# A change to a kernel

A Trainium2 kernel in raw Bass. Each change is traced through the code before it is run; then its result is given, and at the end why.

## The inputs

From the reference program:

~~~python
D_MODEL = 1024
BATCH = 1
SEQ = 256
DEPTH = 1
DEC_BATCH = 1
DEC_SEQ = 512
PAST_LEN = 128
GRID_W = 64
D_MIX = D_MODEL
D_ATTN = D_MIX // 2
D_CONV = D_MIX - D_ATTN
HEAD_DIM = 64
N_HEADS = D_ATTN // HEAD_DIM
NA_ROWS_MAX = 8
NA_COLS = 16
CONV_WIDTH = 31
N_GROUPS = 4
EXPERTS_PER_GROUP = 8
N_EXPERTS = N_GROUPS * EXPERTS_PER_GROUP
TOP_K = 2
D_EXPERT = D_MODEL // 2
MOE_BLOCK = 128
EPS = 1e-6
D_IN = 3 * D_ATTN + 2 * D_CONV
kernel_name = 'hymba_natten_conformer_hmoe_encoder'
_drawn_inputs = setup_inputs
def setup_inputs(seed: int = 0) -> dict:
    key = jax.random.key(seed)
    ks = jax.random.split(key, 24)
    f32 = jnp.float32
    nrm = lambda k, s, sc: jax.random.normal(k, s, f32) * sc
    return {
        'x_prompt': nrm(ks[0], (BATCH, SEQ, D_MODEL), 1.0),
        'x_sample': nrm(ks[1], (DEC_BATCH, DEC_SEQ, D_MODEL), 1.0),
        'norm1_g': 1.0 + nrm(ks[2], (DEPTH, D_MODEL), 0.02),
        'w_in': nrm(ks[3], (DEPTH, D_MODEL, D_IN), D_MODEL ** -0.5),
        'rpb': nrm(ks[4], (DEPTH, N_HEADS, 2 * NA_ROWS_MAX - 1, 2 * NA_COLS - 1), 0.1),
        'attn_out_g': 1.0 + nrm(ks[5], (DEPTH, D_ATTN), 0.02),
        'conv_w': nrm(ks[6], (DEPTH, CONV_WIDTH, D_CONV), CONV_WIDTH ** -0.5),
        'conv_b': nrm(ks[7], (DEPTH, D_CONV), 0.02),
        'conv_ln_g': 1.0 + nrm(ks[8], (DEPTH, D_CONV), 0.02),
        'conv_ln_b': nrm(ks[9], (DEPTH, D_CONV), 0.02),
        'conv_out_g': 1.0 + nrm(ks[10], (DEPTH, D_CONV), 0.02),
        'w_out': nrm(ks[11], (DEPTH, D_MIX, D_MODEL), D_MIX ** -0.5),
        'norm2_g': 1.0 + nrm(ks[12], (DEPTH, D_MODEL), 0.02),
        'w_group': nrm(ks[13], (DEPTH, D_MODEL, N_GROUPS), D_MODEL ** -0.5),
        'b_group': nrm(ks[14], (DEPTH, N_GROUPS), 0.01),
        'w_expert': nrm(ks[15], (DEPTH, N_GROUPS, D_MODEL, EXPERTS_PER_GROUP), D_MODEL ** -0.5),
        'b_expert': nrm(ks[16], (DEPTH, N_GROUPS, EXPERTS_PER_GROUP), 0.01),
        'w_e_gate': nrm(ks[17], (DEPTH, N_EXPERTS, D_MODEL, D_EXPERT), D_MODEL ** -0.5),
        'w_e_up': nrm(ks[18], (DEPTH, N_EXPERTS, D_MODEL, D_EXPERT), D_MODEL ** -0.5),
        'w_e_down': nrm(ks[19], (DEPTH, N_EXPERTS, D_EXPERT, D_MODEL), D_EXPERT ** -0.5),
        'final_g': 1.0 + nrm(ks[20], (D_MODEL,), 0.02),
    }
def setup_inputs(seed=0):
    import zlib
    import numpy as np
    out = dict(_drawn_inputs(seed))
    spreads = {}
    factors = {'conv_ln_g': 2.76,
     'conv_out_g': 2.671,
     'b_group': 15.766,
     'b_expert': 15.764,
     'final_g': 8.711,
     'attn_out_g': 4.898,
     'conv_ln_b': 5.516,
     'norm2_g': 3.916}
    for name, (base, spread) in spreads.items():
        noise = np.random.default_rng([zlib.crc32(name.encode()), seed]).standard_normal(out[name].shape)
        drawn = base * np.exp(spread * noise) if base else spread * noise
        out[name] = __import__('jax').numpy.asarray(drawn.astype(out[name].dtype))
    for name, factor in factors.items():
        out[name] = (out[name] * factor).astype(out[name].dtype)
    return out
~~~

## The kernel

This version passes the check below. Parts that the changes do not touch are left out, as marked.

~~~python
from contextlib import ExitStack
import numpy as np
import concourse.bass as bass
from concourse import mybir
ALU = mybir.AluOpType
ACT = mybir.ActivationFunctionType
F32 = mybir.dt.float32
I32 = mybir.dt.int32
U32 = mybir.dt.uint32
AX = mybir.AxisListType
P = 128
D = 1024
KD = D // P
GRID = 64
LS, LP = 512, 256
T = LS + LP
NT = T // P
NTS = LS // P
RS, RP = LS // GRID, LP // GRID
H, DH = 8, 64
DA = H * DH
JC = (D - DA) // P
TAPS = 31
HALO = TAPS // 2
EPS = 1e-6
NEG = -1e30
G, EG = 4, 8
E = G * EG
F = 512
KF = F // P
BLK = 64
MAXB = 2 * T // BLK + E
XROWS = -(-(MAXB + 1) * BLK // P) * P
ZERO_TILES = -(-XROWS // P // 8)
NR = G + E
MAXN = T // BLK
RPBW = 127
RPBROWS = 15
VARIANTS = [(RS, 16, 0, 0, 32), (RS, 16, 16, 8, 32), (RS, 16, 48, 32, 32), (RP, 32, 0, 0, 64), (RP, 32, 32, 0, 64)]
NV = len(VARIANTS)
VARIANT_OF = [0, 1, 1, 2, 3, 4]
KEYS_AT = [0, 64, 192, 256, LS, LS]
VALUES_AT = [(0, 2), (1, 3), (3, 5), (4, 6), (7, 8), (7, 8)]
STRIP_ROWS = [2 * v[0] - 1 for v in VARIANTS]
STRIP_SIZE = [v[1] * n * v[4] for v, n in zip(VARIANTS, STRIP_ROWS)]
STRIP_AT = [sum(STRIP_SIZE[:i]) for i in range(NV)]
STRIPS = sum(STRIP_SIZE)
V_N1, V_CW, V_CB, V_LG, V_LB, V_GO = 0, KD, KD + JC * TAPS, KD + JC * TAPS + JC, KD + JC * TAPS + 2 * JC, KD + JC * TAPS + 3 * JC
NVEC = V_GO + KD
CHUNKS = [("conv", 0), ("v", 0), ("v", 1), ("qk", 0), ("conv", 1), ("qk", 1), ("conv", 2), ("qk", 2), ("qk", 3), ("conv", 3)]
WBUFS = 3
OUT_CHUNKS = 4
def chunk_columns(kind, i):
    if kind == "conv":
        return 3 * DA + P * i, 3 * DA + (D - DA) + P * i
    if kind == "qk":
        return P * i, DA + P * i
    return 2 * DA + 2 * P * i, 2 * DA + 2 * P * i + P
def plan():
    order, att, taps, left, qk_done = [], 0, [], NATT, 0
    for c, (kind, i) in enumerate(CHUNKS):
        for g in range(NT if kind == "v" else 4):
            for half in range(2):
                order.append(("win", c, g, half))
                if att < min(NATT, 12 * qk_done):
                    order.append(("att", att))
                    att += 1
                for _ in range(3 if kind == "v" or g < 2 else 2):
                    if taps:
                        order.append(("tap", *taps.pop(0)))
# ... lines 71 to 82 left out
NATT = H * NT + 2
ORDER = plan()
def accumulation_groups():
    at, n = {}, 0
    for c, (kind, _) in enumerate(CHUNKS):
        for g in range(NT if kind == "v" else 4):
            at[c, g] = n
            n += 1
    return at
GROUP_AT = accumulation_groups()
RAW_AFTER = {3: (0, 1), 5: (2, 3), 7: (4,), 8: (5,), 9: (6,), 10: (7,)}
def taken_out():
    out, copies = {}, 0
    for (c, g), n in GROUP_AT.items():
        kind, i = CHUNKS[c]
        if kind == "conv":
            out[n] = ("sig" if g % 2 else "z", 2 * i + g // 2 + 1)
        else:
            copies += 1
            out[n] = ("copy", copies)
    return out
TAKEN_OUT = taken_out()
def copies_after(kind, i):
    c = CHUNKS.index((kind, i))
    return TAKEN_OUT[GROUP_AT[c, (NT if kind == "v" else 4) - 1]][1]
def arrivals():
    at, count = [], [0] * WBUFS
    for c in range(len(CHUNKS) + OUT_CHUNKS):
        count[c % WBUFS] += 32 if c < len(CHUNKS) else 16
        at.append(count[c % WBUFS])
    return at
WIN_TARGET = arrivals()
def encoder(nc, x_prompt, x_sample, w_in, rpb, vectors, w_out, norm2, router_w, router_b,
            w_gate, w_up, w_down, final_g, y_prompt, y_sample):
    strips = nc.dram_tensor("strips", (H, STRIPS), F32, kind="Internal").ap()
    rows = nc.dram_tensor("rows", (XROWS, D), F32, kind="Internal").ap()
    def rows_of(x_p, x_s, t):
        if t < NTS:
            n = P // RS
            return x_s[0].rearrange("(r c) d -> c r d", c=GRID)[n * t:n * t + n]
        n = P // RP
        return x_p[0].rearrange("(r c) d -> c r d", c=GRID)[n * (t - NTS):n * (t - NTS) + n]
    with ExitStack() as ctx:
        def sb(name, shape, dt=F32):
            return ctx.enter_context(nc.sbuf_tensor(name, shape, dt))
        def sem(name):
            return ctx.enter_context(nc.semaphore(name))
        ring = sb("ring", [P, 2, (2 * KD * F + KF * D)])
        slot0, slot1 = ring[:, 0, :], ring[:, 1, :]
        hT = slot1[:, 0:KD * T].rearrange("p (k n) -> p k n", k=KD)
        mT = hT
        wst = slot1[:, KD * T:].rearrange("p (b k n) -> p b k n", b=WBUFS, k=KD)
        qT = slot0[:, 0:4 * T].rearrange("p (j n) -> p j n", j=4)
        kT = slot0[:, 4 * T:8 * T].rearrange("p (j n) -> p j n", j=4)
        vals = slot0[:, 8 * T:8 * T + 9 * DA].rearrange("p (j n) -> p j n", j=9)
        mask = slot0[:, 8 * T + 9 * DA:8 * T + 9 * DA + NV * 256].rearrange("p (v n) -> p v n", v=NV)
        gate_w = [ring[:, s, 0:KD * F].rearrange("p (k f) -> p k f", k=KD) for s in range(2)]
        up_w = [ring[:, s, KD * F:2 * KD * F].rearrange("p (k f) -> p k f", k=KD) for s in range(2)]
        down_w = [ring[:, s, 2 * KD * F:].rearrange("p (k d) -> p k d", k=KF) for s in range(2)]
        gath = slot0[:, 0:4 * D].rearrange("p (b j d) -> p b j d", b=2, j=2)
        x = sb("x", [P, NT, D])
        ZW = HALO + LS + HALO + LP + HALO
        CW = ZW - 2 * HALO
        mid = sb("mid", [P, 2 * ZW + 2 * CW + JC * T + 4 * NV * 256])
        zpad = mid[:, 0:2 * ZW].rearrange("p (b n) -> p b n", b=2)
        conv = mid[:, 2 * ZW:2 * ZW + 2 * CW].rearrange("p (b n) -> p b n", b=2)
        o = 2 * ZW + 2 * CW
        conv_out = mid[:, o:o + JC * T].rearrange("p (j n) -> p j n", j=JC)
        zn = mid[:, o:o + NT * 512].rearrange("p (t n) -> p t n", t=NT)
        o += JC * T
        raw = mid[:, o:o + 2 * NV * 256].rearrange("p (b v n) -> p b v n", b=2, v=NV)
        bias = mid[:, o + 2 * NV * 256:].rearrange("p (b v n) -> p b v n", b=2, v=NV)
        h2 = mid[:, 0:NT * D].rearrange("p (t d) -> p t d", t=NT)
        h2T = mid[:, NT * D:NT * D + 2 * D].rearrange("p (b k n) -> p b k n", b=2, k=KD)
        xb = mid[0:BLK, 0:D]
        xT = mid[:, D:D + KD * BLK].rearrange("p (k n) -> p k n", k=KD)
        sG = mid[64:128, 2 * D:2 * D + F]
        hb = mid[0:BLK, 2 * D + F:2 * D + 2 * F]
        hbT = mid[:, 3 * D:3 * D + KF * BLK].rearrange("p (k n) -> p k n", k=KF)
        yb = mid[:, 3 * D + 512:4 * D]
        attn = sb("attn", [P, NT, DA])
        fin_g = attn[:, 0:2, :].rearrange("p a b -> p (a b)")
        scr = sb("scr", [P, 3 * D])
        xs = scr[:, 0:2 * D].rearrange("p (b d) -> p b d", b=2)
        junk = scr[:, 2 * D:3 * D]
        neg_s = scr[:, 0:512].rearrange("p (b n) -> p b n", b=2)
        prob = scr[:, 512:1024].rearrange("p (b n) -> p b n", b=2)
        probT = scr[:, 1024:1536].rearrange("p (b n) -> p b n", b=2)
        sig = scr[:, 1536:2048]
        sq = scr[:, 0:1024].rearrange("p (b n) -> p b n", b=2)
        n2 = sb("n2", [P, D])
        zeros = sb("zeros", [P, D])
        vec = sb("vec", [P, NVEC])
        wr = sb("wr", [P, KD, NR])
        br = sb("br", [P, NR])
        ident = sb("ident", [P, P])
        tri = sb("tri", [P, P])
        ones = sb("ones", [P, P])
        w8 = sb("w8", [P, EG])
        w4 = sb("w4", [P, G])
        thr = sb("thr", [P, MAXN - 1])
        half_neg = sb("half_neg", [P, NT])
        ss1 = sb("ss1", [P, NT]); r1 = sb("r1", [P, NT])
        ssa = sb("ssa", [P, NT]); ra = sb("ra", [P, NT])
        ssc = sb("ssc", [P, NT]); rc = sb("rc", [P, NT])
        ss2 = sb("ss2", [P, NT]); r2 = sb("r2", [P, NT])
        ssf = sb("ssf", [P, NT]); rf = sb("rf", [P, NT])
        bst = sb("bst", [P, NT, 6]); mv = sb("mv", [P, NT, 2]); rl = sb("rl", [P, NT])
        nmax = sb("nmax", [P, 2]); rsum = sb("rsum", [P, 2, NT]); rinv = sb("rinv", [P, 2, NT])
        lg = sb("lg", [P, NT, NR])
        g1 = sb("g1", [P, NT]); gd = sb("gd", [P, NT, G]); ge = sb("ge", [P, NT, G])
        gpi = sb("gpi", [P, NT]); gp = sb("gp", [P, NT])
        t4 = sb("t4", [P, NT, G]); t1 = sb("t1", [P, NT]); ohg = sb("ohg", [P, NT, G])
        es = sb("es", [P, NT, EG]); es2 = sb("es2", [P, NT, EG])
        m1 = sb("m1", [P, NT]); m2 = sb("m2", [P, NT]); t8 = sb("t8", [P, NT, EG])
        oh = sb("oh", [P, 2, NT, EG])
        dd = sb("dd", [P, NT]); ex = sb("ex", [P, NT]); gate1 = sb("gate1", [P, NT]); gate2 = sb("gate2", [P, NT])
        o = (NT + 2) * D
        el = mid[:, o:o + NT * E].rearrange("p (t g e) -> p t g e", t=NT, g=G)
        sel = mid[:, o + NT * E:o + 3 * NT * E].rearrange("p (j t e) -> p j t e", j=2, t=NT)
        both = mid[:, o + 3 * NT * E:o + 4 * NT * E].rearrange("p (t e) -> p t e", t=NT)
        pos = mid[:, o + 4 * NT * E:o + 5 * NT * E].rearrange("p (t e) -> p t e", t=NT)
        posd = mid[:, o + 5 * NT * E:o + 6 * NT * E].rearrange("p (t e) -> p t e", t=NT)
        cmpb = mid[:, o + 6 * NT * E:o + 6 * NT * E + E * (MAXN - 1)].rearrange("p (e n) -> p e n", e=E)
        cnt = sb("cnt", [P, E]); nblk = sb("nblk", [P, E])
        onesr = sb("onesr", [P, E]); endb = sb("endb", [P, E]); st64 = sb("st64", [P, E])
        destf = sb("destf", [P, 2, NT])
        dest = sb("dest", [P, 2, NT], U32)
        table = sb("table", [1, 3 * E], I32)
        ps = ctx.enter_context(nc.psum_tensor("ps", [P, 8, 512], F32))
        x_in = [sem(f"x_in{t}") for t in range(NT)]
        vec_in, small_in, n2_in, fin_in = sem("vec_in"), sem("small_in"), sem("n2_in"), sem("fin_in")
        win_in = [sem(f"win_in{b}") for b in range(WBUFS)]
        strip_out, raw_in = sem("strip_out"), [sem("raw_in0"), sem("raw_in1")]
        zero_out = sem("zero_out")
        consts = sem("consts")
        sq1, root1, xs_ready, xps, h_ready = sem("sq1"), sem("root1"), sem("xs_ready"), sem("xps"), sem("h_ready")
        win_done = sem("win_done")
        copy_done = sem("copy_done")
        sig_ready, z_done, conv_done = sem("sig_ready"), sem("z_done"), sem("conv_done")
        bias_ready, zeros_ready, ssc_ready = sem("bias_ready"), sem("zeros_ready"), sem("ssc_ready")
        s_done, neg_done, exp_done, pt_done, ptc_done, o_done, attn_done = (
            sem("s_done"), sem("neg_done"), sem("exp_done"), sem("pt_done"), sem("ptc_done"), sem("o_done"), sem("attn_done"))
        dch = sem("dch")
        pch = sem("pch")
        ct_done, stat_done, rootl, zn_ready, zt_done, silu_done, sq_ready, ssc_done, ssa_done, rootc, roota = (
            sem("ct_done"), sem("stat_done"), sem("rootl"), sem("zn_ready"), sem("zt_done"), sem("silu_done"),
            sem("sq_ready"), sem("ssc_done"), sem("ssa_done"), sem("rootc"), sem("roota"))
        at_done, mta_done = sem("at_done"), sem("mta_done")
        wout_scaled, wout_done, x2_done = sem("wout_scaled"), sem("wout_done"), sem("x2_done")
        sq2, root2, h2_ready, h2t_done, h2t_ready, lg_done = (
            sem("sq2"), sem("root2"), sem("h2_ready"), sem("h2t_done"), sem("h2t_ready"), sem("lg_done"))
        gd_ready, ge_ready, both_ready, rank_done, dd_ready, ex_ready, dest_ready, table_ready = (
            sem("gd_ready"), sem("ge_ready"), sem("both_ready"), sem("rank_done"), sem("dd_ready"), sem("ex_ready"),
            sem("dest_ready"), sem("table_ready"))
        scattered = sem("scattered")
        gu_in = [[sem(f"gu_in{s}{q}") for q in range(2)] for s in range(2)]
        dn_in = [[sem(f"dn_in{s}{q}") for q in range(2)] for s in range(2)]
        xb_in, xt_ps, xt_ready, gu_done, sg_ready, hb_ready, ht_ps, ht_ready, y_done, y_evac, y_out = (
            sem("xb_in"), sem("xt_ps"), sem("xt_ready"), sem("gu_done"), sem("sg_ready"), sem("hb_ready"),
            sem("ht_ps"), sem("ht_ready"), sem("y_done"), sem("y_evac"), sem("y_out"))
        pe_passed, pool_passed = sem("pe_passed"), sem("pool_passed")
        gath_in = [sem("gath_in0"), sem("gath_in1")]
        xf_done, sqf, rootf, fin_done, out_done = sem("xf_done"), sem("sqf"), sem("rootf"), sem("fin_done"), sem("out_done")
        block = ctx.enter_context(nc.Block())
        def columns(g):
            return g % 2, (slice(0, LS) if g < 2 else slice(LS, T)), (LS if g < 2 else LP)
        def scale_w_out(pool, n):
            c = len(CHUNKS) + n
            pool.wait_ge(win_in[c % WBUFS], WIN_TARGET[c])
            w = wst[:, c % WBUFS, :, :]
            nc.gpsimd.tensor_tensor(w, w, vec[:, V_GO:V_GO + KD].unsqueeze(2).to_broadcast([P, KD, 2 * P]),
                                    ALU.mult).then_inc(wout_scaled, 1)
        def logits(pe, t):
            pe.wait_ge(h2t_ready, t + 1)
            for k in range(KD):
                mm = pe.matmul(ps[:, 6, t * NR:(t + 1) * NR], h2T[:, t % 2, k, :], wr[:, k, :],
                               start=(k == 0), stop=(k == KD - 1))
            mm.then_inc(lg_done, 1)
        @block.sync
        def _(sp):
            def load_win(c):
                b = c % WBUFS
                if c >= WBUFS:
                    last = c - WBUFS
                    sp.wait_ge(win_done, GROUP_AT[last, (NT if CHUNKS[last][0] == "v" else 4) - 1] + 1)
                for sub, col in enumerate(chunk_columns(*CHUNKS[c])):
                    sp.dma_start(wst[:, b, :, sub * P:(sub + 1) * P],
                                 w_in[0, :, col:col + P].rearrange("(k p) n -> p k n", p=P)).then_inc(win_in[b], 16)
            def load_raw(h):
                for v, (R, nq, q0, k0, nk) in enumerate(VARIANTS):
                    src = bass.AP(strips.tensor, h * STRIPS + STRIP_AT[v] + (R - 1) * nk,
                                  [[STRIP_ROWS[v] * nk, nq], [-nk, R], [1, R * nk]])
                    sp.dma_start(raw[:, h % 2, v, :], src).then_inc(raw_in[h % 2], 16)
            for t in range(NT):
                sp.dma_start(x[:, t, :], rows_of(x_prompt, x_sample, t)).then_inc(x_in[t], 16)
                if t == 0:
                    sp.dma_start(vec[:], vectors).then_inc(vec_in, 16)
                if t == 2:
                    load_win(0)
            sp.dma_start(wr[:], router_w.rearrange("p (k n) -> p k n", k=KD)).then_inc(small_in, 16)
            sp.dma_start(br[:], bass.AP(router_b.tensor, 0, [[0, P], [1, NR]])).then_inc(small_in, 16)
            sp.dma_start(n2[:], bass.AP(norm2.tensor, 0, [[0, P], [1, D]])).then_inc(n2_in, 16)
            load_win(1)
            load_win(2)
            def heads_after(c):
                for h in RAW_AFTER.get(c, ()):
                    if h == 0:
                        sp.wait_ge(strip_out, 16 * H * NV)
                    if h >= 2:
                        sp.wait_ge(bias_ready, h - 1)
                    load_raw(h)
            for c in range(WBUFS, len(CHUNKS)):
                load_win(c)
                heads_after(c)
            for n in range(OUT_CHUNKS):
                c = len(CHUNKS) + n
                if n < WBUFS:
                    last = c - WBUFS
                    sp.wait_ge(win_done, GROUP_AT[last, 3] + 1)
                else:
                    sp.wait_ge(wout_done, NT * (n - WBUFS + 1))
                sp.dma_start(wst[:, c % WBUFS, :, :], w_out[0, :, 2 * P * n:2 * P * (n + 1)].rearrange(
                    "(k p) n -> p k n", p=P)).then_inc(win_in[c % WBUFS], 16)
                heads_after(c)
            def load_expert(e, s, gu_wait, dn_wait):
                if gu_wait is not None:
                    sp.wait_ge(gu_done, gu_wait)
                for q in range(2):
                    ks = slice(q * KD // 2, (q + 1) * KD // 2)
                    sp.dma_start(gate_w[s][:, ks, :], w_gate[0, bass.ds(e, 1)].rearrange(
                        "e (p k) f -> p (e k) f", p=P)[:, ks, :]).then_inc(gu_in[s][q], 16)
                    sp.dma_start(up_w[s][:, ks, :], w_up[0, bass.ds(e, 1)].rearrange(
                        "e (p k) f -> p (e k) f", p=P)[:, ks, :]).then_inc(gu_in[s][q], 16)
                if dn_wait is not None:
                    sp.wait_ge(y_done, dn_wait)
                for q in range(2):
                    ks = slice(q * KF // 2, (q + 1) * KF // 2)
                    sp.dma_start(down_w[s][:, ks, :], w_down[0, bass.ds(e, 1)].rearrange(
                        "e (p k) d -> p (e k) d", p=P)[:, ks, :]).then_inc(dn_in[s][q], 16)
            sp.wait_ge(o_done, H * NT)
            load_expert(0, 0, None, None)
            sp.wait_ge(wout_done, NT * OUT_CHUNKS)
            load_expert(1, 1, None, None)
            sp.wait_ge(table_ready, 1)
            with sp.Fori(1, E // 2) as i:
                for s in range(2):
                    end = sp.value_load(table[0:1, bass.ds(2 * i + (2 * E - 2 + s), 1)], min_val=1, max_val=MAXB)
                    load_expert(2 * i + s, s, end, end)
            sp.dma_start(fin_g, bass.AP(final_g.tensor, 0, [[0, P], [1, D]])).then_inc(fin_in, 16)
            for t in range(NT):
                sp.wait_ge(fin_done, t + 1)
                sp.dma_start(rows_of(y_prompt, y_sample, t), x[:, t, :]).then_inc(out_done, 16)
            sp.wait_ge(out_done, 16 * NT)
        @block.gpsimd
        def _(pool):
            n_link = [0]
            def link(ins):
                n_link[0] += 1
                ins.then_inc(pch, 1)
                pool.wait_ge(pch, n_link[0])
            link(nc.gpsimd.memset(ident[:], 0.0))
# ... lines 345 to 353 left out
            nc.gpsimd.iota(w4[:], [[-1, G]], base=G, channel_multiplier=0,
                           allow_small_or_imprecise_dtypes=True).then_inc(consts, 1)
            nc.gpsimd.iota(thr[:], [[BLK, MAXN - 1]], base=BLK, channel_multiplier=0,
                           allow_small_or_imprecise_dtypes=True).then_inc(consts, 1)
            nc.gpsimd.memset(onesr[:], 1.0).then_inc(consts, 1)
            def root(out, in_, scale, ready, n):
                link(nc.gpsimd.tensor_scalar(out, in_, scale, EPS, ALU.mult, ALU.add))
                nc.gpsimd.tensor_tensor(out, out, half_neg[:, 0:n], ALU.pow).then_inc(ready, 1)
# ... lines 362 to 365 left out
            link(nc.gpsimd.memset(mask[:], 0.0))
            for v, (R, nq, q0, k0, nk) in enumerate(VARIANTS):
                lo = mask[:, v, 0:(48 - k0) * R] if k0 + nk > 48 else mask[:, v, :]
                n = min(nk, 48 - k0)
# ... lines 370 to 378 left out
            for h in range(H):
                b = h % 2
                pool.wait_ge(raw_in[b], 16 * NV * (h // 2 + 1))
                if h >= 2:
                    pool.wait_ge(neg_done, NT * (h - 1))
# ... lines 384 to 400 left out
            for t in range(NT):
                pool.wait_ge(silu_done, JC * (t + 1))
                if t >= 2:
                    pool.wait_ge(ssc_done, t - 1)
# ... lines 405 to 416 left out
            for t in range(NT):
                for j in range(2):
                    pool.indirect_dma_start(
                        out=rows, out_offset=bass.IndirectOffsetOnAxis(ap=dest[:, j, t:t + 1], axis=0),
                        in_=h2[:, t, :], in_offset=None).then_inc(scattered, 16)
            pool.wait_ge(scattered, 16 * 2 * NT)
            pool.wait_ge(table_ready, 1)
            total = pool.value_load(table[0:1, 3 * E - 1:3 * E], min_val=E, max_val=MAXB)
            def load_rows(b):
                pool.dma_start(xb, rows[bass.ds(b * BLK, BLK), :]).then_inc(xb_in, 16)
            load_rows(0)
            with pool.Fori(0, total) as b:
                pool.wait_ge(xt_ps, b + 1)
                load_rows(b + 1)
                pool.wait_ge(y_evac, 2 * b + 3)
                pool.dma_start(rows[bass.ds(b * BLK, BLK), :].rearrange("p (h c) -> h p c", h=2), yb).then_inc(y_out, 16)
            pool.wait_ge(y_out, 16 * total)
            pool.wait_ge(xb_in, 16 * total + 16)
            pool.sem_inc(pool_passed, 1)
            for t in range(NT):
                if t >= 2:
                    pool.wait_ge(xf_done, t - 1)
                for j in range(2):
                    pool.indirect_dma_start(
                        out=gath[:, t % 2, j, :], out_offset=None, in_=rows,
                        in_offset=bass.IndirectOffsetOnAxis(ap=dest[:, j, t:t + 1], axis=0)).then_inc(gath_in[t % 2], 16)
                if t >= 1:
                    pool.wait_ge(sqf, t)
# ... lines 445 to 448 left out
        def _(pe):
# ... lines 450 to 477 left out
            def scores(u):
                h, t = divmod(u, NT)
                p0 = (h % 2) * DH
                if t == 0:
                    pe.wait_ge(copy_done, copies_after("qk", h // 2))
                if u >= 2:
                    pe.wait_ge(neg_done, u - 1)
                pe.matmul(ps[:, 2 + u % 2, 0:256], qT[p0:p0 + DH, h // 2, t * P:(t + 1) * P],
                          kT[p0:p0 + DH, h // 2, KEYS_AT[t]:KEYS_AT[t] + 256], start=True, stop=True).then_inc(s_done, 1)
            def turn(u):
                pe.wait_ge(exp_done, u + 1)
                if u >= 2:
                    pe.wait_ge(ptc_done, u - 1)
                for c in range(2):
                    mm = pe.transpose(ps[:, 4 + u % 2, c * P:(c + 1) * P], prob[:, u % 2, c * P:(c + 1) * P], ident[:])
                mm.then_inc(pt_done, 1)
            def values(u):
                h, t = divmod(u, NT)
                pe.wait_ge(ptc_done, u + 1)
                if u == 0:
                    pe.wait_ge(copy_done, copies_after("v", 1))
                if t == 0 and h >= 2:
                    pe.wait_ge(attn_done, h - 1)
                for c in range(2):
                    mm = pe.matmul(ps[:, 6 + h % 2, t * DH:(t + 1) * DH], probT[:, u % 2, c * P:(c + 1) * P],
                                   vals[:, VALUES_AT[t][c], h * DH:(h + 1) * DH], start=(c == 0), stop=(c == 1))
                mm.then_inc(o_done, 1)
            for what, *a in ORDER:
                if what == "win":
                    win(*a)
                elif what == "att":
# ... lines 509 to 513 left out
                    if k >= 2:
                        values(k - 2)
            pe.wait_ge(conv_done, JC)
            pe.wait_ge(copy_done, copies_after("qk", 3))
            pe.wait_ge(ptc_done, H * NT)
# ... lines 519 to 530 left out
            for t in range(NT):
                pe.wait_ge(zn_ready, t + 1)
                if t >= 2:
                    pe.wait_ge(silu_done, JC * (t - 1))
                for j in range(JC):
                    mm = pe.transpose(ps[:, 6 + t % 2, j * P:(j + 1) * P], zn[:, t, j * P:(j + 1) * P], ident[:])
# ... lines 537 to 544 left out
            for n in range(OUT_CHUNKS):
                c = len(CHUNKS) + n
                pe.wait_ge(wout_scaled, n + 1)
                for t in range(NT):
# ... lines 549 to 551 left out
                    for k in range(KD):
                        part = k // JC
                        mm = pe.matmul(ps[:, 2 + g % 2, part * 2 * P:(part + 1) * 2 * P], mT[:, k, t * P:(t + 1) * P],
                                       wst[:, c % WBUFS, k, :], start=(k % JC == 0), stop=(k % JC == JC - 1))
                    mm.then_inc(wout_done, 1)
            pe.wait_ge(x2_done, OUT_CHUNKS * NT)
            for t in range(NT):
                pe.wait_ge(h2_ready, t + 1)
                if t >= 2:
                    pe.wait_ge(h2t_ready, t - 1)
# ... lines 562 to 568 left out
            pe.wait_ge(both_ready, 1)
            for t in range(NT):
                for q in range(t + 1):
                    pe.matmul(ps[:, 0, t * E:(t + 1) * E], tri[:] if q == t else ones[:], both[:, q, :],
                              start=(q == 0), stop=(q == t))
            for t in range(NT):
                mm = pe.matmul(ps[:, 1, 0:E], ones[:], both[:, t, :], start=(t == 0), stop=(t == NT - 1))
            mm.then_inc(rank_done, 1)
            def turn_rows():
                for k in range(KD):
                    mm = pe.transpose(ps[:, 4, k * BLK:(k + 1) * BLK], xb[:, k:D:KD], ident[0:BLK, 0:BLK])
                mm.then_inc(xt_ps, 1)
            def expert_block(b, s, gu_target, dn_target):
                pe.wait_ge(xt_ready, b + 1)
                for k in range(KD):
                    if k % (KD // 2) == 0:
                        pe.wait_ge(gu_in[s][k // (KD // 2)], gu_target)
                    pe.matmul(ps[0:BLK, 0, :], xT[:, k, :], gate_w[s][:, k, :], start=(k == 0), stop=(k == KD - 1))
                    mm = pe.matmul(ps[BLK:2 * BLK, 1, :], xT[:, k, :], up_w[s][:, k, :],
                                   start=(k == 0), stop=(k == KD - 1))
                mm.then_inc(gu_done, 1)
                pe.wait_ge(xb_in, 16 * b + 32)
                pe.sem_inc(pe_passed, 1)
                turn_rows()
                pe.wait_ge(hb_ready, b + 1)
                pe.sem_inc(pe_passed, 1)
                for k in range(KF):
                    mm = pe.transpose(ps[:, 5, k * BLK:(k + 1) * BLK], hb[:, k:F:KF], ident[0:BLK, 0:BLK])
                mm.then_inc(ht_ps, 1)
                pe.wait_ge(ht_ready, b + 1)
                pe.wait_ge(y_evac, 2 * b + 1)
                for k in range(KF):
                    if k % (KF // 2) == 0:
                        pe.wait_ge(dn_in[s][k // (KF // 2)], dn_target)
                    pe.matmul(ps[0:BLK, 2, :], hbT[:, k, :], down_w[s][:, k, 0:512], start=(k == 0), stop=(k == KF - 1))
                    mm = pe.matmul(ps[BLK:2 * BLK, 3, :], hbT[:, k, :], down_w[s][:, k, 512:1024],
                                   start=(k == 0), stop=(k == KF - 1))
                mm.then_inc(y_done, 1)
            pe.wait_ge(table_ready, 1)
            pe.wait_ge(xb_in, 16)
            turn_rows()
            with pe.Fori(0, E // 2) as i:
                for s in range(2):
                    n = pe.value_load(table[0:1, bass.ds(2 * i + s, 1)], min_val=1, max_val=MAXN)
                    first = pe.value_load(table[0:1, bass.ds(2 * i + (E + s), 1)], min_val=0, max_val=MAXB - 1)
                    with pe.Fori(0, n) as j:
                        expert_block(first + j, s, 32 * i + 32, 16 * i + 16)
        @block.scalar
        def _(act):
            for h in range(H):
                for v, (R, nq, q0, k0, nk) in enumerate(VARIANTS):
                    first_row = RPBROWS // 2 - (R - 1)
                    src = bass.AP(rpb.tensor, (h * RPBROWS + first_row) * RPBW + RPBW // 2 + k0 - q0,
                                  [[RPBW, STRIP_ROWS[v]], [-1, nq], [1, nk]])
                    dst = strips[h, STRIP_AT[v]:STRIP_AT[v] + STRIP_SIZE[v]].rearrange(
                        "(c r k) -> r c k", c=nq, r=STRIP_ROWS[v])
                    act.dma_start(dst, src).then_inc(strip_out, 16)
                if h < NT:
                    act.wait_ge(x_in[h], 16)
# ... lines 628 to 630 left out
            def win(c, g, half):
# ... lines 632 to 636 left out
                if kind == "conv":
# ... lines 638 to 641 left out
                    nc.scalar.activation(sig[:, 0:size], ps[:, 1, 0:size], ACT.Sigmoid).then_inc(sig_ready, 1)
                elif kind == "qk":
                    sub, cols, size = columns(g)
                    nc.scalar.activation((kT if sub else qT)[:, i, cols], ps[:, n % 2, 0:size], ACT.Copy,
                                         scale=1.0 if sub else DH ** -0.5).then_inc(copy_done, 1)
                else:
                    cs = slice(2 * P * i, 2 * P * (i + 1))
                    src = ps[:, n % 2, 0:2 * P]
                    dst = vals[:, 2 * g, cs] if g < NTS else vals[:, 3 + g, cs]
# ... lines 651 to 655 left out
            def exponentials(u):
                h, t = divmod(u, NT)
                act.wait_ge(neg_done, u + 1)
                if u >= 2:
                    act.wait_ge(pt_done, u - 1)
                if t == 0 and h >= 2:
                    act.wait_ge(attn_done, h - 1)
                nc.scalar.activation(prob[:, u % 2, :], neg_s[:, u % 2, :], ACT.Exp, scale=-1.0,
                                     bias=nmax[:, u % 2:u % 2 + 1],
                                     accum_out=rsum[:, h % 2, t:t + 1]).then_inc(exp_done, 1)
            def turned(u):
                act.wait_ge(pt_done, u + 1)
                if u >= 2:
                    act.wait_ge(o_done, u - 1)
                nc.scalar.activation(probT[:, u % 2, :], ps[:, 4 + u % 2, 0:256], ACT.Copy).then_inc(ptc_done, 1)
# ... lines 671 to 685 left out
            for t in range(NT):
                act.wait_ge(at_done, t + 1)
                nc.scalar.activation(mT[:, 0:JC, t * P:(t + 1) * P],
                                     ps[:, 6 + t % 2, :].rearrange("p (j n) -> p j n", j=JC), ACT.Copy).then_inc(mta_done, 1)
            for t in range(NT):
                act.wait_ge(zt_done, t + 1)
# ... lines 692 to 712 left out
            total = act.value_load(table[0:1, 3 * E - 1:3 * E], min_val=E, max_val=MAXB)
            def expert_block(b, first):
                act.wait_ge(gu_done, b + 1)
                nc.scalar.activation(sG, ps[0:BLK, 0, :], ACT.Silu).then_inc(sg_ready, 1)
                act.wait_ge(ht_ps, b + 1)
                nc.scalar.activation(hbT.rearrange("p k n -> p (k n)"), ps[:, 5, 0:KF * BLK], ACT.Copy).then_inc(ht_ready, 1)
                act.wait_ge(y_done, b + 1)
                if not first:
                    act.wait_ge(y_out, 16 * b)
                nc.scalar.activation(yb[0:BLK, :], ps[0:BLK, 2, :], ACT.Copy).then_inc(y_evac, 1)
            expert_block(0, True)
            with act.Fori(1, total) as b:
# ... lines 725 to 731 left out
        def _(dve):
            n_link = [0]
            def link(ins):
                n_link[0] += 1
                ins.then_inc(dch, 1)
                dve.wait_ge(dch, n_link[0])
# ... lines 738 to 741 left out
            for t in range(NT + 1):
                if t < NT:
                    dve.wait_ge(root1, t + 1)
                    if t >= 2:
                        dve.wait_ge(xps, t - 1)
                    nc.vector.tensor_scalar(xs[:, t % 2, :], x[:, t, :], r1[:, t:t + 1], None, ALU.mult).then_inc(xs_ready, 1)
                if t >= 1:
                    q = t - 1
# ... lines 750 to 754 left out
            def glu(c, g, half):
                kind, i = CHUNKS[c]
                if kind != "conv" or g % 2 == 0 or half == 0:
                    return
                m = 2 * i + g // 2
                dve.wait_ge(sig_ready, m + 1)
                at, R, n = (HALO, RS, LS) if g < 2 else (HALO + LS + HALO, RP, LP)
                nc.vector.tensor_tensor(zpad[:, i % 2, at:at + n].rearrange("p (r c) -> p c r", c=GRID),
                                        ps[:, 0, 0:n].rearrange("p (c r) -> p c r", r=R),
                                        sig[:, 0:n].rearrange("p (c r) -> p c r", r=R), ALU.mult).then_inc(z_done, 1)
                dve.wait_ge(z_done, m + 1)
# ... lines 766 to 781 left out
            def shifted(u):
                h, t = divmod(u, NT)
                dve.wait_ge(s_done, u + 1)
                if t == 0:
                    dve.wait_ge(bias_ready, h + 1)
                if u >= 2:
                    dve.wait_ge(exp_done, u - 1)
                nc.vector.tensor_tensor_reduce(out=neg_s[:, u % 2, :], in0=ps[:, 2 + u % 2, 0:256],
                                               in1=bias[:, h % 2, VARIANT_OF[t], :], scale=-1.0, scalar=3e38,
                                               op0=ALU.add, op1=ALU.min,
                                               accum_out=nmax[:, u % 2:u % 2 + 1]).then_inc(neg_done, 1)
            def head_out(h):
                dve.wait_ge(o_done, NT * (h + 1))
                link(nc.vector.reciprocal(rinv[:, h % 2, :], rsum[:, h % 2, :]))
                nc.vector.tensor_tensor(attn[:, :, h * DH:(h + 1) * DH],
                                        ps[:, 6 + h % 2, 0:NT * DH].rearrange("p (t d) -> p t d", t=NT),
                                        rinv[:, h % 2, :].unsqueeze(2).to_broadcast([P, NT, DH]),
                                        ALU.mult).then_inc(attn_done, 1)
# ... lines 800 to 822 left out
            for n in range(OUT_CHUNKS):
                for t in range(NT):
                    g = n * NT + t
                    dve.wait_ge(wout_done, g + 1)
                    xn = x[:, t, 2 * P * n:2 * P * (n + 1)]
                    link(nc.vector.scalar_tensor_tensor(xn, ps[:, 2 + g % 2, 0:2 * P], ra[:, t:t + 1], xn, ALU.mult, ALU.add))
# ... lines 829 to 831 left out
            for t in range(NT):
                dve.wait_ge(root2, t + 1)
                nc.vector.scalar_tensor_tensor(h2[:, t, :], x[:, t, :], r2[:, t:t + 1], n2[:],
                                               ALU.mult, ALU.mult).then_inc(h2_ready, 1)
            dve.wait_ge(lg_done, NT)
            dve.wait_ge(small_in, 32)
            V = nc.vector
            def over(a, n):
                return a.unsqueeze(2).to_broadcast([P, NT, n])
            def same(a, shape):
                return a.unsqueeze(1).to_broadcast([P, NT, shape])
            def first_max(onehot, values, top, order, tmp, n):
                link(V.tensor_reduce(top, values, AX.X, ALU.max))
                link(V.tensor_tensor(tmp, values, over(top, n), ALU.is_equal))
                link(V.tensor_tensor(tmp, tmp, same(order, n), ALU.mult))
                link(V.tensor_reduce(t1[:], tmp, AX.X, ALU.max))
                link(V.tensor_tensor(onehot, tmp, over(t1[:], n), ALU.is_equal))
# ... lines 849 to 889 left out
            V.memset(t1[:], 0.0).then_inc(y_evac, 1)
            V.tensor_copy(table[0:1, 2 * E:3 * E], endb[0:1, :]).then_inc(table_ready, 1)
            dve.wait_ge(table_ready, 1)
            total = dve.value_load(table[0:1, 3 * E - 1:3 * E], min_val=E, max_val=MAXB)
            def rows_in(b):
                dve.wait_ge(xt_ps, b + 1)
                nc.vector.tensor_copy(xT.rearrange("p k n -> p (k n)"), ps[:, 4, :]).then_inc(xt_ready, 1)
            def expert_block(b, first):
                dve.wait_ge(sg_ready, b + 1)
                nc.vector.tensor_tensor(hb, ps[BLK:2 * BLK, 1, :], sG, ALU.mult).then_inc(hb_ready, 1)
                rows_in(b + 1)
                dve.wait_ge(y_done, b + 1)
                if not first:
                    dve.wait_ge(y_out, 16 * b)
                nc.vector.tensor_copy(yb[BLK:2 * BLK, :], ps[BLK:2 * BLK, 3, :]).then_inc(y_evac, 1)
            rows_in(0)
            expert_block(0, True)
            with dve.Fori(1, total) as b:
                expert_block(b, False)
            dve.wait_ge(fin_in, 16)
            for t in range(NT + 1):
                if t < NT:
# ... lines 912 to 920 left out
def kernel(x_prompt, x_sample, norm1_g, w_in, rpb, attn_out_g, conv_w, conv_b, conv_ln_g, conv_ln_b, conv_out_g,
# ... lines 922 to 924 left out
    def by_partition(a):
        return np.ascontiguousarray(np.asarray(a).reshape(-1, P).T)
# ... lines 927 to 941 left out
    for name, a in arrays.items():
        a = np.ascontiguousarray(a)
        ins["in_" + name] = a
        args.append(nc.dram_tensor("in_" + name, a.shape, mybir.dt.from_np(a.dtype), kind="ExternalInput").ap())
    for name, like in (("y_prompt", x_prompt), ("y_sample", x_sample)):
        args.append(nc.dram_tensor("out_" + name, np.shape(like), F32, kind="ExternalOutput").ap())
# ... lines 948 to 951 left out
~~~

## The check

Each version is built for the chip and then run in the instruction-level simulator with its race detector on. The run must end, and the outputs must be finite and agree with the reference within bounds. A version can fail by a data race, a semaphore race, a deadlock, NaN or inf, wrong values, a read of memory that it has not written, or a refusal by the build. The simulator fills memory that was never written with NaN and refuses most reads of bytes that still belong to an earlier tile.

## Change 1, to the kernel above

~~~diff
--- before.py
+++ after.py
@@ -34,6 +34,7 @@
 ZERO_TILES = -(-XROWS // P // 8)
 NR = G + E
 MAXN = T // BLK
+SLOTS = 3
 RPBW = 127
 RPBROWS = 15
 VARIANTS = [(RS, 16, 0, 0, 32), (RS, 16, 16, 8, 32), (RS, 16, 48, 32, 32), (RP, 32, 0, 0, 64), (RP, 32, 32, 0, 64)]
@@ -136,14 +137,14 @@
         kT = slot0[:, 4 * T:8 * T].rearrange("p (j n) -> p j n", j=4)
         vals = slot0[:, 8 * T:8 * T + 9 * DA].rearrange("p (j n) -> p j n", j=9)
         mask = slot0[:, 8 * T + 9 * DA:8 * T + 9 * DA + NV * 256].rearrange("p (v n) -> p v n", v=NV)
-        gate_w = [ring[:, s, 0:KD * F].rearrange("p (k f) -> p k f", k=KD) for s in range(2)]
-        up_w = [ring[:, s, KD * F:2 * KD * F].rearrange("p (k f) -> p k f", k=KD) for s in range(2)]
-        down_w = [ring[:, s, 2 * KD * F:].rearrange("p (k d) -> p k d", k=KF) for s in range(2)]
         gath = slot0[:, 0:4 * D].rearrange("p (b j d) -> p b j d", b=2, j=2)
         x = sb("x", [P, NT, D])
         ZW = HALO + LS + HALO + LP + HALO
         CW = ZW - 2 * HALO
-        mid = sb("mid", [P, 2 * ZW + 2 * CW + JC * T + 4 * NV * 256])
+        MID = 2 * ZW + 2 * CW + JC * T + 4 * NV * 256
+        big = sb("big", [P, MID + NT * DA + 3 * D])
+        mid, attn, scr = big[:, 0:MID], big[:, MID:MID + NT * DA], big[:, MID + NT * DA:]
+        attn = attn.rearrange("p (t n) -> p t n", t=NT)
         zpad = mid[:, 0:2 * ZW].rearrange("p (b n) -> p b n", b=2)
         conv = mid[:, 2 * ZW:2 * ZW + 2 * CW].rearrange("p (b n) -> p b n", b=2)
         o = 2 * ZW + 2 * CW
@@ -154,15 +155,19 @@
         bias = mid[:, o + 2 * NV * 256:].rearrange("p (b v n) -> p b v n", b=2, v=NV)
         h2 = mid[:, 0:NT * D].rearrange("p (t d) -> p t d", t=NT)
         h2T = mid[:, NT * D:NT * D + 2 * D].rearrange("p (b k n) -> p b k n", b=2, k=KD)
-        xb = mid[0:BLK, 0:D]
-        xT = mid[:, D:D + KD * BLK].rearrange("p (k n) -> p k n", k=KD)
-        sG = mid[64:128, 2 * D:2 * D + F]
-        hb = mid[0:BLK, 2 * D + F:2 * D + 2 * F]
-        hbT = mid[:, 3 * D:3 * D + KF * BLK].rearrange("p (k n) -> p k n", k=KF)
-        yb = mid[:, 3 * D + 512:4 * D]
-        attn = sb("attn", [P, NT, DA])
-        fin_g = attn[:, 0:2, :].rearrange("p a b -> p (a b)")
-        scr = sb("scr", [P, 3 * D])
+        slot2_gu, slot2_dn = big[:, (NT + 2) * D:(NT + 2) * D + 2 * KD * F], big[:, 0:KF * D]
+        gus = [slot0[:, 0:2 * KD * F], slot1[:, 0:2 * KD * F], slot2_gu]
+        dns = [slot0[:, 2 * KD * F:], slot1[:, 2 * KD * F:], slot2_dn]
+        gate_w = [g[:, 0:KD * F].rearrange("p (k f) -> p k f", k=KD) for g in gus]
+        up_w = [g[:, KD * F:].rearrange("p (k f) -> p k f", k=KD) for g in gus]
+        down_w = [d.rearrange("p (k d) -> p k d", k=KF) for d in dns]
+        o = KF * D
+        xb = big[0:BLK, o:o + D]
+        xT = big[:, o + D:o + D + KD * BLK].rearrange("p (k n) -> p k n", k=KD)
+        sG = big[64:128, o + 2 * D:o + 2 * D + F]
+        hb = big[0:BLK, o + 2 * D + F:o + 2 * D + 2 * F]
+        hbT = big[:, o + 3 * D:o + 3 * D + KF * BLK].rearrange("p (k n) -> p k n", k=KF)
+        yb = big[:, o + 3 * D + 512:o + 4 * D]
         xs = scr[:, 0:2 * D].rearrange("p (b d) -> p b d", b=2)
         junk = scr[:, 2 * D:3 * D]
         neg_s = scr[:, 0:512].rearrange("p (b n) -> p b n", b=2)
@@ -171,6 +176,7 @@
         sig = scr[:, 1536:2048]
         sq = scr[:, 0:1024].rearrange("p (b n) -> p b n", b=2)
         n2 = sb("n2", [P, D])
+        fin_g = n2[:]
         zeros = sb("zeros", [P, D])
         vec = sb("vec", [P, NVEC])
         wr = sb("wr", [P, KD, NR])
@@ -197,7 +203,7 @@
         m1 = sb("m1", [P, NT]); m2 = sb("m2", [P, NT]); t8 = sb("t8", [P, NT, EG])
         oh = sb("oh", [P, 2, NT, EG])
         dd = sb("dd", [P, NT]); ex = sb("ex", [P, NT]); gate1 = sb("gate1", [P, NT]); gate2 = sb("gate2", [P, NT])
-        o = (NT + 2) * D
+        o = NT * D
         el = mid[:, o:o + NT * E].rearrange("p (t g e) -> p t g e", t=NT, g=G)
         sel = mid[:, o + NT * E:o + 3 * NT * E].rearrange("p (j t e) -> p j t e", j=2, t=NT)
         both = mid[:, o + 3 * NT * E:o + 4 * NT * E].rearrange("p (t e) -> p t e", t=NT)
@@ -236,8 +242,9 @@
             sem("gd_ready"), sem("ge_ready"), sem("both_ready"), sem("rank_done"), sem("dd_ready"), sem("ex_ready"),
             sem("dest_ready"), sem("table_ready"))
         scattered = sem("scattered")
-        gu_in = [[sem(f"gu_in{s}{q}") for q in range(2)] for s in range(2)]
-        dn_in = [[sem(f"dn_in{s}{q}") for q in range(2)] for s in range(2)]
+        gate_in = [[sem(f"gate_in{s}{q}") for q in range(2)] for s in range(SLOTS)]
+        up_in = [[sem(f"up_in{s}{q}") for q in range(2)] for s in range(SLOTS)]
+        dn_in = [[sem(f"dn_in{s}{q}") for q in range(2)] for s in range(SLOTS)]
         xb_in, xt_ps, xt_ready, gu_done, sg_ready, hb_ready, ht_ps, ht_ready, y_done, y_evac, y_out = (
             sem("xb_in"), sem("xt_ps"), sem("xt_ready"), sem("gu_done"), sem("sg_ready"), sem("hb_ready"),
             sem("ht_ps"), sem("ht_ready"), sem("y_done"), sem("y_evac"), sem("y_out"))
@@ -305,31 +312,55 @@
                 sp.dma_start(wst[:, c % WBUFS, :, :], w_out[0, :, 2 * P * n:2 * P * (n + 1)].rearrange(
                     "(k p) n -> p k n", p=P)).then_inc(win_in[c % WBUFS], 16)
                 heads_after(c)
-            def load_expert(e, s, gu_wait, dn_wait):
-                if gu_wait is not None:
-                    sp.wait_ge(gu_done, gu_wait)
+            def in_order(s):
                 for q in range(2):
                     ks = slice(q * KD // 2, (q + 1) * KD // 2)
-                    sp.dma_start(gate_w[s][:, ks, :], w_gate[0, bass.ds(e, 1)].rearrange(
-                        "e (p k) f -> p (e k) f", p=P)[:, ks, :]).then_inc(gu_in[s][q], 16)
-                    sp.dma_start(up_w[s][:, ks, :], w_up[0, bass.ds(e, 1)].rearrange(
-                        "e (p k) f -> p (e k) f", p=P)[:, ks, :]).then_inc(gu_in[s][q], 16)
-                if dn_wait is not None:
-                    sp.wait_ge(y_done, dn_wait)
+                    yield gate_in[s][q], gate_w[s], w_gate, ks
+                    yield up_in[s][q], up_w[s], w_up, ks
                 for q in range(2):
-                    ks = slice(q * KF // 2, (q + 1) * KF // 2)
-                    sp.dma_start(down_w[s][:, ks, :], w_down[0, bass.ds(e, 1)].rearrange(
-                        "e (p k) d -> p (e k) d", p=P)[:, ks, :]).then_inc(dn_in[s][q], 16)
+                    yield dn_in[s][q], down_w[s], w_down, slice(q * KF // 2, (q + 1) * KF // 2)
+            def load(e, landed, to, w, ks):
+                sp.dma_start(to[:, ks, :], w[0, bass.ds(e, 1)].rearrange(
+                    "e (p k) f -> p (e k) f", p=P)[:, ks, :]).then_inc(landed, 16)
+            def load_gate_up(e, s):
+                for l in list(in_order(s))[0:4]:
+                    load(e, *l)
+            def load_down(e, s):
+                for l in list(in_order(s))[4:]:
+                    load(e, *l)
+            def load_expert(i, s):
+                e = SLOTS * i + s
+                end = sp.value_load(table[0:1, bass.ds(e + (2 * E - SLOTS), 1)], min_val=1, max_val=MAXB)
+                before = list(in_order((s - 1) % SLOTS))[-2:]
+                loads = list(in_order(s))
+                for n, l in enumerate(loads):
+                    if n < 2:
+                        sp.wait_ge(before[n][0], 16 * i + (16 if s else 0))
+                    else:
+                        sp.wait_ge(loads[n - 2][0], 16 * i + 16)
+                    if n == 0:
+                        sp.wait_ge(gu_done, end)
+                    elif n == 4:
+                        sp.wait_ge(y_done, end)
+                    load(e, *l)
             sp.wait_ge(o_done, H * NT)
-            load_expert(0, 0, None, None)
+            load_gate_up(0, 0)
+            load_down(0, 0)
+            sp.wait_ge(wout_done, 1)
+            load_gate_up(2, 2)
             sp.wait_ge(wout_done, NT * OUT_CHUNKS)
-            load_expert(1, 1, None, None)
+            load_gate_up(1, 1)
+            load_down(1, 1)
+            sp.wait_ge(scattered, 16 * 2 * NT)
+            load_down(2, 2)
+            sp.wait_ge(h2_ready, NT)
+            sp.dma_start(fin_g, bass.AP(final_g.tensor, 0, [[0, P], [1, D]])).then_inc(fin_in, 16)
             sp.wait_ge(table_ready, 1)
-            with sp.Fori(1, E // 2) as i:
-                for s in range(2):
-                    end = sp.value_load(table[0:1, bass.ds(2 * i + (2 * E - 2 + s), 1)], min_val=1, max_val=MAXB)
-                    load_expert(2 * i + s, s, end, end)
-            sp.dma_start(fin_g, bass.AP(final_g.tensor, 0, [[0, P], [1, D]])).then_inc(fin_in, 16)
+            with sp.Fori(1, E // SLOTS) as i:
+                for s in range(SLOTS):
+                    load_expert(i, s)
+            for e in range(E // SLOTS * SLOTS, E):
+                load_expert(e // SLOTS, e % SLOTS)
             for t in range(NT):
                 sp.wait_ge(fin_done, t + 1)
                 sp.dma_start(rows_of(y_prompt, y_sample, t), x[:, t, :]).then_inc(out_done, 16)
@@ -578,12 +609,14 @@
                 for k in range(KD):
                     mm = pe.transpose(ps[:, 4, k * BLK:(k + 1) * BLK], xb[:, k:D:KD], ident[0:BLK, 0:BLK])
                 mm.then_inc(xt_ps, 1)
-            def expert_block(b, s, gu_target, dn_target):
+            def expert_block(b, s, target):
                 pe.wait_ge(xt_ready, b + 1)
                 for k in range(KD):
                     if k % (KD // 2) == 0:
-                        pe.wait_ge(gu_in[s][k // (KD // 2)], gu_target)
+                        pe.wait_ge(gate_in[s][k // (KD // 2)], target)
                     pe.matmul(ps[0:BLK, 0, :], xT[:, k, :], gate_w[s][:, k, :], start=(k == 0), stop=(k == KD - 1))
+                    if k % (KD // 2) == 0:
+                        pe.wait_ge(up_in[s][k // (KD // 2)], target)
                     mm = pe.matmul(ps[BLK:2 * BLK, 1, :], xT[:, k, :], up_w[s][:, k, :],
                                    start=(k == 0), stop=(k == KD - 1))
                 mm.then_inc(gu_done, 1)
@@ -599,7 +632,7 @@
                 pe.wait_ge(y_evac, 2 * b + 1)
                 for k in range(KF):
                     if k % (KF // 2) == 0:
-                        pe.wait_ge(dn_in[s][k // (KF // 2)], dn_target)
+                        pe.wait_ge(dn_in[s][k // (KF // 2)], target)
                     pe.matmul(ps[0:BLK, 2, :], hbT[:, k, :], down_w[s][:, k, 0:512], start=(k == 0), stop=(k == KF - 1))
                     mm = pe.matmul(ps[BLK:2 * BLK, 3, :], hbT[:, k, :], down_w[s][:, k, 512:1024],
                                    start=(k == 0), stop=(k == KF - 1))
@@ -607,12 +640,16 @@
             pe.wait_ge(table_ready, 1)
             pe.wait_ge(xb_in, 16)
             turn_rows()
-            with pe.Fori(0, E // 2) as i:
-                for s in range(2):
-                    n = pe.value_load(table[0:1, bass.ds(2 * i + s, 1)], min_val=1, max_val=MAXN)
-                    first = pe.value_load(table[0:1, bass.ds(2 * i + (E + s), 1)], min_val=0, max_val=MAXB - 1)
-                    with pe.Fori(0, n) as j:
-                        expert_block(first + j, s, 32 * i + 32, 16 * i + 16)
+            def expert(e, s, target):
+                n = pe.value_load(table[0:1, bass.ds(e, 1)], min_val=1, max_val=MAXN)
+                first = pe.value_load(table[0:1, bass.ds(e + E, 1)], min_val=0, max_val=MAXB - 1)
+                with pe.Fori(0, n) as j:
+                    expert_block(first + j, s, target)
+            with pe.Fori(0, E // SLOTS) as i:
+                for s in range(SLOTS):
+                    expert(SLOTS * i + s, s, 16 * i + 16)
+            for e in range(E // SLOTS * SLOTS, E):
+                expert(e, e % SLOTS, 16 * (e // SLOTS + 1))
         @block.scalar
         def _(act):
             for h in range(H):
~~~

### Trace

1. Inventory, in diff order.
   - `SLOTS = 3`.
   - `mid`, `attn` and `scr` become views of one tensor `big`.
   - The weight views become three slots. Slot 2 gate/up is `big[8192:16384]` and slot 2 down is `big[0:4096]`.
   - `xb`, `xT`, `sG`, `hb`, `hbT`, `yb` move up by 4096 floats.
   - `fin_g` moves from `attn` to `n2`.
   - Routing scratch (`el` to `cmpb`) moves from offset 8192 to 6144.
   - `gu_in` splits into `gate_in` and `up_in`, three slots each; `dn_in` gets three slots.
   - SP: new load order, throttling waits, and the `fin_g` load comes earlier.
   - PE: split waits, ten trips of three experts, then two unrolled experts.

2. Space. ZW = 813 and CW = 783, so MID = 1626 + 1566 + 3072 + 5120 = 11384. `big` is 11384 + 3072 + 3072 = 17528 floats, exactly the sum of the three old tensors. Nothing grows. About 109 semaphores are named, against the 256 on the core, of which some are reserved.

3. Map of `big`.
   - `attn` is 11384..14456 and `scr` is 14456..17528. `xs` ends at 16504 and `junk` is 16504..17528.
   - Slot 2 down is 0..4096, `xb` 4096..5120, `xT` 5120..5632, `sG` 6144..6656, `hb` 6656..7168, `hbT` 7168..7424, `yb` 7680..8192, slot 2 gate/up 8192..16384.
   - No two of the expert-phase buffers overlap, and `junk` starts 120 floats above slot 2.

4. Does the early `load_gate_up(2, 2)` overwrite live data? It covers part of `raw`, all of `bias` and `attn`, and `scr[0:1928]`, which includes `neg_s`, `prob`, `probT`, `sig`, `sq` and most of `xs`. SP first passes `o_done` 48, which follows every score, exponential and value product, so `raw`, `bias`, `neg_s`, `prob` and `probT` are finished. `wout_done` ≥ 1 looks thin. However, SP's own w_out loop at n = 3 already executed `sp.wait_ge(wout_done, NT * (n - WBUFS + 1))`, which is 6. The sixth group follows PE's transposes of `attn`.

5. Could squares of `attn`, or of the convolution in `sq`, still be read then? Their exact instructions are left out. The out projection alternates `ps[:, 2 + g % 2, ...]`, so group 5 needs group 3's bank evacuated. DVE evacuates using `ra[:, t:t + 1]`. `root` makes `ra` after the attention sums of squares. The conv sums feed `rc` likewise, but DVE's use of it is in left-out lines 829 to 831. PE's own part, lines 537 to 544, precedes the projection in program order. Printed lines support the order; the unseen ones cannot be checked.

6. Later users of `scr` while slot 2 is filling: the second and final norms need a square destination, which is left out. `junk` is the only view that serves, by its name and [P, D] size, and it is outside slot 2. `xs` belongs to the first norm. No printed line reuses low `scr`.

7. Routing scratch. It spans 6144..7648 (1152 + 352 floats), inside `h2T` at 6144..8192. DVE writes it after `dve.wait_ge(lg_done, NT)`. `lg_done` 6 means PE has finished all reads of `h2T`, and the copies into it came earlier. `h2` ends at 6144, so its tiles are not touched while the scatter reads them.

8. Expert buffers against routing scratch: `sG`, `hb` and `hbT` overlap `el`, `sel`, `both`, `pos`, `posd` and `cmpb`. PE's reads of `both` end at `rank_done`. DVE's reads precede the `table_ready` copy in its queue. ACT writes `sG` only after `gu_done` 1, which needs `xt_ready` 1 from DVE's later `rows_in(0)`. `hbT` follows `hb_ready`. Closed by that chain.

9. `xb` and `xT` lie in `h2` tiles 4 and 5. Pool's `load_rows(0)` follows `pool.wait_ge(scattered, 16 * 2 * NT)` = 192, all twelve scatters at 16 each. `xT` is written after `xt_ps` 1, hence after `xb_in` 16. Slot 2 down overwrites tiles 0 to 3 after SP's own wait for `scattered` 192. PE's `h2` transposes precede `lg_done`, and so precede the scatter.

10. `fin_g` in `n2`: `h2_ready` 6 is reached when DVE's sixth product, the last printed reader of `n2`, completes. The load follows that wait. DVE waits for `fin_in` 16 before the final stage. The shape [P, D] is unchanged.

11. Does `in_order` agree with its slices? It yields gate q0, up q0, gate q1, up q1, down q0, down q1. `[0:4]` and `[4:]` split gate/up from down. K slices are 0..3 and 4..7, then 0..1 and 2..3, matching PE's waits at k = 0, 4 and k = 0, 2.

12. SP loop values.
   - First, i = 1, s = 0: e = 3, table index 3 + 61 = 64 = `endb[0]`. `before` is `dn_in[2]` ≥ 16, issued before the loop.
   - i = 1, s = 1: e = 4, index 65, `dn_in[0]` ≥ 32, issued just before.
   - Middle, i = 5, s = 2: e = 17, index 78 = `endb[14]`, `dn_in[1]` ≥ 96 after six loads.
   - Last in loop, i = 9, s = 2: e = 29, index 90.
   - Tail: e = 30 waits `dn_in[2]` ≥ 160, ten loads. e = 31 has index 92 and waits `dn_in[0]` ≥ 176, eleven loads.
   - Within an expert, load n waits for load n − 2 at 16i + 16, already issued.

13. Overwrite of a slot in use: gate/up loads follow `gu_done` ≥ the end of expert e − 3, and down loads follow `y_done` ≥ the same end. These are the previous users of the slot. Each semaphore has one DMA in flight, because PE waited for the previous one before those counts rose. The DMA page's warning about sharing a semaphore between transfers in flight is respected.

14. Deadlock: to reach the end of e − 3, PE needs only experts already issued. SP's landing waits concern DMAs already issued. `scattered` and `h2_ready` depend on nothing SP issues afterwards. No cycle forms.

15. PE: i = 0 target 16, i = 9 target 160, tail 16 · (30 // 3 + 1) = 176. Slots 0 and 1 receive eleven loads (176), slot 2 ten (160). The first block index comes from `table[e + E]`, as before. Each up matmul follows its own up wait, and accumulation starts are unchanged.

16. Final gather writes slot 0 after `y_out` 16 · total, so every expert product is complete. Operands keep partition starts 0 and 64 for `hb`/`sG`, and the rearranged views are plain slices.

17. Weighing: no printed line gives a fault. The riskiest access is the early fill of slot 2 gate/up over `attn` and `scr`. It is closed by the n = 3 wait for `wout_done` 6 and the bank alternation behind it. Remaining doubt lies in left-out norm lines and in builder limits on the added unrolled register loads. The forecast is a pass.

Verdict before the run: it passes the check (chance of passing: 85 in 100).

### Result

The version passed the check.

## Why change 1 passed

A near version failed with a semaphore race:

~~~text
SemaphoreRace: SP (I-4053) waits for semaphore $171 gu_in00 >= 48, which can be met by SP (I-203) (incremented it to 48) and also by SP (I-205) (incremented it to 64): on hardware the wait may pass after either.
~~~

From that version to this one (the hunks that bear on the fault; 2 others are left out):

~~~diff
--- before.py
+++ after.py
@@ -243,5 +243,6 @@
             sem("dest_ready"), sem("table_ready"))
         scattered = sem("scattered")
-        gu_in = [[sem(f"gu_in{s}{q}") for q in range(2)] for s in range(SLOTS)]
+        gate_in = [[sem(f"gate_in{s}{q}") for q in range(2)] for s in range(SLOTS)]
+        up_in = [[sem(f"up_in{s}{q}") for q in range(2)] for s in range(SLOTS)]
         dn_in = [[sem(f"dn_in{s}{q}") for q in range(2)] for s in range(SLOTS)]
         xb_in, xt_ps, xt_ready, gu_done, sg_ready, hb_ready, ht_ps, ht_ready, y_done, y_evac, y_out = (
@@ -312,38 +313,35 @@
                     "(k p) n -> p k n", p=P)).then_inc(win_in[c % WBUFS], 16)
                 heads_after(c)
-            def load_gate_up(e, s):
+            def in_order(s):
                 for q in range(2):
                     ks = slice(q * KD // 2, (q + 1) * KD // 2)
-                    sp.dma_start(gate_w[s][:, ks, :], w_gate[0, bass.ds(e, 1)].rearrange(
-                        "e (p k) f -> p (e k) f", p=P)[:, ks, :]).then_inc(gu_in[s][q], 16)
-                    sp.dma_start(up_w[s][:, ks, :], w_up[0, bass.ds(e, 1)].rearrange(
-                        "e (p k) f -> p (e k) f", p=P)[:, ks, :]).then_inc(gu_in[s][q], 16)
+                    yield gate_in[s][q], gate_w[s], w_gate, ks
+                    yield up_in[s][q], up_w[s], w_up, ks
+                for q in range(2):
+                    yield dn_in[s][q], down_w[s], w_down, slice(q * KF // 2, (q + 1) * KF // 2)
+            def load(e, landed, to, w, ks):
+                sp.dma_start(to[:, ks, :], w[0, bass.ds(e, 1)].rearrange(
+                    "e (p k) f -> p (e k) f", p=P)[:, ks, :]).then_inc(landed, 16)
+            def load_gate_up(e, s):
+                for l in list(in_order(s))[0:4]:
+                    load(e, *l)
             def load_down(e, s):
-                for q in range(2):
-                    ks = slice(q * KF // 2, (q + 1) * KF // 2)
-                    sp.dma_start(down_w[s][:, ks, :], w_down[0, bass.ds(e, 1)].rearrange(
-                        "e (p k) d -> p (e k) d", p=P)[:, ks, :]).then_inc(dn_in[s][q], 16)
-            def two_before(s, i, n):
-                if n < 2:
-                    s, i = (s - 1, i) if s else (SLOTS - 1, i - 1)
-                    sp.wait_ge(dn_in[s][n], 16 * i + 16)
-                elif n < 6:
-                    sp.wait_ge(gu_in[s][(n - 2) // 2], 32 * i + 16 * (n % 2 + 1))
+                for l in list(in_order(s))[4:]:
+                    load(e, *l)
             def load_expert(i, s):
                 e = SLOTS * i + s
                 end = sp.value_load(table[0:1, bass.ds(e + (2 * E - SLOTS), 1)], min_val=1, max_val=MAXB)
-                sp.wait_ge(gu_done, end)
-                for q in range(2):
-                    ks = slice(q * KD // 2, (q + 1) * KD // 2)
-                    for n, (to, w) in enumerate(((gate_w, w_gate), (up_w, w_up))):
-                        two_before(s, i, 2 * q + n)
-                        sp.dma_start(to[s][:, ks, :], w[0, bass.ds(e, 1)].rearrange(
-                            "e (p k) f -> p (e k) f", p=P)[:, ks, :]).then_inc(gu_in[s][q], 16)
-                sp.wait_ge(y_done, end)
-                for q in range(2):
-                    ks = slice(q * KF // 2, (q + 1) * KF // 2)
-                    two_before(s, i, 4 + q)
-                    sp.dma_start(down_w[s][:, ks, :], w_down[0, bass.ds(e, 1)].rearrange(
-                        "e (p k) d -> p (e k) d", p=P)[:, ks, :]).then_inc(dn_in[s][q], 16)
+                before = list(in_order((s - 1) % SLOTS))[-2:]
+                loads = list(in_order(s))
+                for n, l in enumerate(loads):
+                    if n < 2:
+                        sp.wait_ge(before[n][0], 16 * i + (16 if s else 0))
+                    else:
+                        sp.wait_ge(loads[n - 2][0], 16 * i + 16)
+                    if n == 0:
+                        sp.wait_ge(gu_done, end)
+                    elif n == 4:
+                        sp.wait_ge(y_done, end)
+                    load(e, *l)
             sp.wait_ge(o_done, H * NT)
             load_gate_up(0, 0)
@@ -612,10 +610,12 @@
                     mm = pe.transpose(ps[:, 4, k * BLK:(k + 1) * BLK], xb[:, k:D:KD], ident[0:BLK, 0:BLK])
                 mm.then_inc(xt_ps, 1)
-            def expert_block(b, s, gu_target, dn_target):
+            def expert_block(b, s, target):
                 pe.wait_ge(xt_ready, b + 1)
                 for k in range(KD):
                     if k % (KD // 2) == 0:
-                        pe.wait_ge(gu_in[s][k // (KD // 2)], gu_target)
+                        pe.wait_ge(gate_in[s][k // (KD // 2)], target)
                     pe.matmul(ps[0:BLK, 0, :], xT[:, k, :], gate_w[s][:, k, :], start=(k == 0), stop=(k == KD - 1))
+                    if k % (KD // 2) == 0:
+                        pe.wait_ge(up_in[s][k // (KD // 2)], target)
                     mm = pe.matmul(ps[BLK:2 * BLK, 1, :], xT[:, k, :], up_w[s][:, k, :],
                                    start=(k == 0), stop=(k == KD - 1))
~~~

The easiest place to break is the pacing in `load_expert`: SP waits for the load two places back while the next one is in flight. In the near version gate and up halves shared `gu_in[s][q]`. For s = 0, i = 1, n = 2, `two_before` waits for 32·1 + 16·(0 + 1) = 48, with both `.then_inc(gu_in[s][q], 16)` loads issued on top of 32. The message reports this: I-203 brought the count to 48, I-205 to 64, and either meets the wait. They are likely the gate and up loads.

The rule comes from the message, and the DMA page of the Trainium skill agrees: two DMAs in flight on one semaphore make an intermediate value ambiguous.

Here `in_order` yields `gate_in[s][q]` and `up_in[s][q]` separately. The same wait is `gate_in[0][0]` ≥ 32, which one load alone raises from 16. The previous load on that semaphore had landed, because SP waits `gu_done` ≥ `end`, and PE passed `gate_in` and `up_in` before that count rose. `y_done` does the same for `dn_in`.

In the near version PE waited for `gu_target`; the call that sets it is not printed, but in the kernel before the change it was the full 32·i + 32. If that held, and as the slot was already free, an early pass would likely only loosen pacing. That is not run on a chip.

The trace in hindsight. The forecast was right. Step 13 decided it: "Each semaphore has one DMA in flight", with the reason that PE had waited before the counts rose. Step 12 supplies correct targets.

Step 4 is false where it says the fill "includes `neg_s`, `prob`, `probT`, `sig`": `sig` is `scr[:, 1536:2048]` and the fill ends at 1928, so 392 of its 512 floats are covered.

Steps 4, 5 and 6 rested partly on left-out lines: the attention transposes, the bank wait, the calls of `root`, and the destination of the norm squares. The pass settles for the simulator that those orders hold, and that the builder accepts the unrolled experts.

To carry over. When a change paces DMAs by waiting for an earlier one while later ones are in flight, check for each wait that every increment of that semaphore which the wait does not count is ordered after the wait or after the increments that it counts.
